# A change to a kernel

A Trainium2 kernel in Tile. Each change is traced through the code before it is run; then its result is given, and at the end why.

## The inputs

From the reference program:

~~~python
D_MODEL = 1024
BATCH = 1
SEQ = 1024
DEPTH = 1
GRID_W = 64
CTX_LEN = 256
D_SSD = D_MODEL
SSD_HEADDIM = 64
SSD_HEADS = D_SSD // SSD_HEADDIM
SSD_GROUPS = 4
SSD_HEADS_PER_GROUP = SSD_HEADS // SSD_GROUPS
SSD_STATE = 128
CONV_W = 5
CHUNK = 128
CONV_DIM = D_SSD + 2 * SSD_GROUPS * SSD_STATE
D_FOURIER = D_MODEL // 2
FOURIER_GROUPS = 4
FOURIER_CH = D_FOURIER // FOURIER_GROUPS
D_MIX = D_SSD + D_FOURIER
D_PROJ = D_SSD + CONV_DIM + 2 * SSD_HEADS + D_FOURIER
N_EXPERT_GROUPS = 4
EXPERTS_PER_GROUP = 8
N_EXPERTS = N_EXPERT_GROUPS * EXPERTS_PER_GROUP
TOP_K_INNER = 2
D_EXPERT = D_MODEL // 2
EXPERT_BLOCK = 128
EPS = 1e-6
kernel_name = 'hybrid_ssd_fourier_hmoe_dit_block'
_drawn_inputs = setup_inputs
def setup_inputs(seed: int = 0) -> dict:
    key = jax.random.key(seed)
    ks = jax.random.split(key, 26)
    f32 = jnp.float32
    def nrm(k, shape, scale):
        return jax.random.normal(k, shape, f32) * scale
    def gain(k, shape):
        return 1.0 + 0.05 * jax.random.normal(k, shape, f32)
    dt0 = jnp.exp(jax.random.uniform(ks[10], (DEPTH, 2, SSD_HEADS), f32,
                                     math.log(1e-3), math.log(1e-1)))
    dt_bias = dt0 + jnp.log(-jnp.expm1(-dt0))
    a_log = jnp.log(jax.random.uniform(ks[11], (DEPTH, 2, SSD_HEADS), f32, 1.0, 16.0))
    return {
        'x': nrm(ks[0], (BATCH, SEQ, D_MODEL), 1.0),
        'c': nrm(ks[1], (BATCH, D_MODEL), 1.0),
        'ctx': nrm(ks[2], (BATCH, CTX_LEN, D_MODEL), 1.0),
        'c_ctx': nrm(ks[3], (D_MODEL,), 1.0),
        'w_mod': nrm(ks[4], (DEPTH, D_MODEL, 6 * D_MODEL), D_MODEL ** -0.5),
        'b_mod': nrm(ks[5], (DEPTH, 6 * D_MODEL), 0.02),
        'norm1': gain(ks[6], (DEPTH, D_MODEL)),
        'w_in': nrm(ks[7], (DEPTH, D_MODEL, D_PROJ), D_MODEL ** -0.5),
        'conv_w': nrm(ks[8], (DEPTH, CONV_W, CONV_DIM), CONV_W ** -0.5),
        'conv_b': nrm(ks[9], (DEPTH, CONV_DIM), 0.02),
        'dt_bias': dt_bias,
        'a_log': a_log,
        'd_skip': gain(ks[12], (DEPTH, SSD_HEADS)),
        'ssd_norm': gain(ks[13], (DEPTH, D_SSD)),
        'w_four': nrm(ks[14], (DEPTH, FOURIER_GROUPS, FOURIER_CH, FOURIER_CH), FOURIER_CH ** -0.5),
        'w_out': nrm(ks[15], (DEPTH, D_MIX, D_MODEL), D_MIX ** -0.5),
        'norm2': gain(ks[16], (DEPTH, D_MODEL)),
        'w_rg': nrm(ks[17], (DEPTH, D_MODEL, N_EXPERT_GROUPS), D_MODEL ** -0.5),
        'b_rg': nrm(ks[18], (DEPTH, N_EXPERT_GROUPS), 0.01),
        'w_re': nrm(ks[19], (DEPTH, N_EXPERT_GROUPS, D_MODEL, EXPERTS_PER_GROUP), D_MODEL ** -0.5),
        'b_re': nrm(ks[20], (DEPTH, N_EXPERT_GROUPS, EXPERTS_PER_GROUP), 0.01),
        'w_eg': nrm(ks[21], (DEPTH, N_EXPERTS, D_MODEL, D_EXPERT), D_MODEL ** -0.5),
        'w_eu': nrm(ks[22], (DEPTH, N_EXPERTS, D_MODEL, D_EXPERT), D_MODEL ** -0.5),
        'w_ed': nrm(ks[23], (DEPTH, N_EXPERTS, D_EXPERT, D_MODEL), D_EXPERT ** -0.5),
        'final_norm': gain(ks[24], (D_MODEL,)),
    }
def setup_inputs(seed=0):
    import zlib
    import numpy as np
    out = dict(_drawn_inputs(seed))
    spreads = {}
    factors = {'d_skip': 5.047, 'b_rg': 3.161, 'b_re': 3.959}
    for name, (base, spread) in spreads.items():
        noise = np.random.default_rng([zlib.crc32(name.encode()), seed]).standard_normal(out[name].shape)
        drawn = base * np.exp(spread * noise) if base else spread * noise
        out[name] = jnp.asarray(drawn.astype(out[name].dtype))
    for name, factor in factors.items():
        out[name] = (out[name] * factor).astype(out[name].dtype)
    return out
~~~

## The kernel

This version passes the check below. Parts that the changes do not touch are left out, as marked.

~~~python
import itertools
from contextlib import ExitStack
import concourse.bass as bass
import concourse.tile as tile
from concourse import mybir
from concourse._compat import with_exitstack
F32 = mybir.dt.float32
F32R = mybir.dt.float32r
I32 = mybir.dt.int32
AF = mybir.ActivationFunctionType
ALU = mybir.AluOpType
AX = mybir.AxisListType
PSUM = bass.MemoryType.PSUM
DRAM = bass.MemoryType.DRAM
P = 128
D = 1024
KT = D // P
L = 1024
LC = 256
NQ = (L + LC) // P
NLAT = L // P
EPS = 1e-6
COL_XS, COL_B, COL_C, COL_DT, COL_F = 1024, 2048, 2560, 3072, 3104
# ... lines 24 to 32 stand in the diff
NRAW = 12
NPRE = (10, 12)
AHEAD = 2
NSPL = 4
XBUFS = {"xe": 5, "ae": 5}
TINY = 1.0e-37
@with_exitstack
def block_kernel(ctx: ExitStack, tc: tile.TileContext, A):
    nc = tc.nc
    V, S, G, T = nc.vector, nc.scalar, nc.gpsimd, nc.tensor
    const = ctx.enter_context(tc.tile_pool(name="const", bufs=1))
    ps = ctx.enter_context(tc.tile_pool(name="ps", bufs=8, space=PSUM))
    dram = ctx.enter_context(tc.tile_pool(name="dram", bufs=1, space=DRAM))
# ... lines 46 to 48 left out
    def row_ap(ap, n, parts=P):
        return bass.AP(tensor=ap.tensor, offset=ap.offset, ap=[[0, parts], [1, n]])
    phase1 = ctx.enter_context(ExitStack())
    wctx = ctx.enter_context(ExitStack())
    stream = wctx.enter_context(tc.tile_pool(name="stream", bufs=2, side="right"))
    begin = ctx.enter_context(ExitStack())
    rows = begin.enter_context(tc.tile_pool(name="rows", bufs=1, side="right"))
    ident0 = rows.tile([P, P], F32, name="ident0")
    nc.scalar.dma_start(ident0, A["k_ident"])
# ... lines 58 to 62 left out
    rows_c = rows.tile([16, P], F32, name="rows_c")
    for i, nm in enumerate(("c", "c_ctx")):
        nc.scalar.dma_start(rows_c[8 * i:8 * i + 8, :],
                            bass.AP(tensor=A[nm].tensor, offset=A[nm].offset, ap=[[P, 8], [1, P]]))
    rows_a = rows.tile([P, P], F32, name="rows_a")
    r = 0
    for nm, n in (("norm1", 8), ("ssd_norm", 8), ("conv_b", 16), ("conv_w", 80), ("b_mod", 16)):
        src = A[nm]
        flat = bass.AP(tensor=src.tensor, offset=src.offset, ap=[[P, n], [1, P]])
        nc.gpsimd.dma_start(rows_a[r:r + n, :], flat)
        r += n
    cols = const.tile([P, 144], F32, name="cols")
    pb = bank()
    T.transpose(pb[:, 0:16], rows_c, ident[:16, :16])
    V.tensor_copy(cols[:, 0:16], pb[:, 0:16])
    sil = const.tile([P, 8, 2], F32, name="sil")
    sil4 = rows.tile([P, 8, 4], F32R, name="sil4")
    th = const.tile([P, 16], F32, name="sil_t")
    S.activation(th, cols[:, 0:16], AF.Tanh, scale=0.5)
    V.scalar_tensor_tensor(th, th, 1.0, cols[:, 0:16], op0=ALU.add, op1=ALU.mult)
# ... lines 83 to 85 left out
    n1_cols = cols[:, 16:24]
    sn_cols = cols[:, 24:32]
    cb_cols = cols[:, 32:48]
    cw_cols = cols[:, 48:128]
    bm_cols = cols[:, 128:144]
# ... lines 91 to 93 left out
    neg_half = const.tile([P, 10], F32, name="neg_half")
    V.memset(neg_half, -0.5)
    ones = const.tile([P, P], F32, name="ones")
    V.memset(ones, 1.0)
    def rsqrt_mean(out, ssq, n, eps, pool):
        t = pool.tile([P, out.shape[1]], F32, name="rs_t", bufs=2)
        V.tensor_scalar(t, ssq, 1.0 / n, eps, op0=ALU.mult, op1=ALU.add)
        G.tensor_tensor(out, t, neg_half[:, : out.shape[1]], op=ALU.pow)
    nc.gpsimd.dma_start(sel4, A["k_sel4"])
    nc.gpsimd.dma_start(tri, A["k_tri"])
    dsk = const.tile([P, 8], F32, name="dsk")
    dsk_all = rows.tile([P, 16], F32, name="dsk_all")
    nc.gpsimd.dma_start(dsk_all, row_ap(A["d_skip"], 16))
    for j in range(2):
        G.tensor_copy(dsk[64 * j:64 * j + 64, :], dsk_all[64 * j:64 * j + 64, j::2])
    x_in = A["x"][0]
    ctx_in = A["ctx"][0]
    w_mod = A["w_mod"][0]
    w_in = A["w_in"][0]
# ... lines 113 to 115 left out
    h_hi = main.tile([P, KT, L], F32R, name="h_hi")
    h_lo = main.tile([P, KT, L], F32R, name="h_lo")
    four_d = dram.tile([4, P, L], F32, name="four_d")
    mod_d = dram.tile([4, D], F32, name="mod_d")
    H0_d = dram.tile([P, 4, 2, 256], F32, name="H0_d")
    order = [(c, P) for g in range(4) for c in (COL_XS + g * 256, COL_XS + g * 256 + P, COL_B + g * P)]
    order.append((COL_DT, 32))
# ... lines 123 to 132 left out
    yb = dram.tile([2 * L, D], F32, name="yb")
    def load_w():
        if nload[0] == len(order):
            return
        col, n = order[nload[0]]
        nload[0] += 1
        i = nload[0] - 20
        if 0 <= i < 2 * NLAT:
            nc.sync.dma_start(yb[i * P:(i + 1) * P], A["k_zero"].to_broadcast([P, D]))
        tag = "wm2" if nload[0] % 2 == 0 and nload[0] < 16 else "w_raw"
        raw = stream.tile([P, KT, P], F32, name="w_raw", tag=tag, bufs=1)
        nc.sync.dma_start(raw[:, :, :n], w_in[:, col:col + n].rearrange("(k p) n -> p k n", p=P))
        hi = stream.tile([P, KT, P], F32R, name="w_hi")
        lo = stream.tile([P, KT, P], F32R, name="w_lo")
        S.activation(hi[:, :, :n], raw[:, :, :n], AF.Copy)
        G.tensor_tensor(lo[:, :, :n], raw[:, :, :n], hi[:, :, :n].bitcast(F32), op=ALU.subtract)
        ready.append((col, hi, lo))
    def next_w(col):
        if not ready:
            load_w()
        c, hi, lo = ready.pop(0)
        assert c == col
        load_w()
        return hi, lo
    def proj(out, w, n, hhi, hlo, t0, t1, step=KT):
        hi, lo = w
        for k in range(KT):
            T.matmul(out, hi[:, k, :n], hhi[:, k, t0:t1], start=(k == 0), stop=False)
            T.matmul(out, hi[:, k, :n], hlo[:, k, t0:t1], start=False, stop=False)
            T.matmul(out, lo[:, k, :n], hhi[:, k, t0:t1], start=False, stop=(k == KT - 1))
# ... lines 163 to 179 left out
    def padded(pool, n, **kw):
        u = pool.tile([P, n + 4], F32, **kw)
        G.memset(u[:, 0:2], 0.0)
        G.memset(u[:, n + 2:n + 4], 0.0)
        return u
    def weave(*parts):
        parts = [[iter(g), w, 0.0] for g, w in parts]
        while parts:
            p = min(parts, key=lambda p: p[2] / p[1])
            try:
                p[2] += next(p[0])
            except StopIteration:
                parts.remove(p)
# ... lines 193 to 198 left out
    def mod_slices(slices):
        if slices[0] == 0:
            rows_b = wk.tile([P, P], F32, name="rows_b", tag="macc")
            for r, src, n in ((0, A["b_mod"][:, 2 * D:], 32), (32, A["norm2"], 8)):
                nc.sync.dma_start(rows_b[r:r + n, :],
                                  bass.AP(tensor=src.tensor, offset=src.offset, ap=[[P, n], [1, P]]))
# ... lines 205 to 209 left out
        def finish(s, acc):
            pt = bank((P, 4))
            for i in range(4):
                T.matmul(pt[:, i:i + 1], acc[:, i * P:(i + 1) * P], ones[:, 0:1], start=True, stop=True)
            cs = slice(4 * s, 4 * s + 4)
            V.tensor_add(mcols[:, cs], pt, bcols[:, cs])
            if s in (4, 5):
                V.scalar_tensor_tensor(mcols[:, cs], mcols[:, cs], 1.0, bcols[:, 4 * s + 16:4 * s + 20],
                                       op0=ALU.add, op1=ALU.mult)
        prev = None
        for s in slices:
            acc = wk.tile([P, MW], F32, name="macc")
            for k in range(0, KT, 2):
                wm = stream.tile([P, 2, MW], F32, name="wm2", tag="wm2", bufs=1)
                nc.sync.dma_start(wm, w_mod[k * P:(k + 2) * P, 2 * D + s * MW:2 * D + (s + 1) * MW]
# ... lines 225 to 231 left out
                if k == 4 and prev:
                    finish(*prev)
# ... lines 234 to 236 left out
        finish(*prev)
# ... lines 238 to 245 left out
    ecs = main.tile([P, 2, NLAT, 16], F32, name="ecs")
    cfx = main.tile([P, 2, NQ, 16], F32, name="cfx")
    nbias = main.tile([P, 2, NLAT, 16], F32, name="nbias")
    csr = main.tile([P, L], F32R, name="csr")
# ... lines 250 to 259 left out
    hc_hi = ctxp.tile([P, KT, LC], F32R, name="hc_hi")
    hc_lo = ctxp.tile([P, KT, LC], F32R, name="hc_lo")
# ... lines 262 to 266 left out
    def load_x(q, src, **kw):
        xt[q] = early.tile([P, D], F32, name=f"xt{q}", **kw)
        nc.sync.dma_start(xt[q], src)
    def norm_in(q0, q1):
        for q in range(q0, q1):
            scr = early.tile([P, D], mybir.dt.bfloat16, name="scr")
            S.activation(scr, xt[q], AF.Square, accum_out=ssq[:, q:q + 1])
        rsqrt_mean(rstd[:, q0:q1], ssq[:, q0:q1], D, EPS, early)
# ... lines 275 to 283 left out
        S.activation(dhi, pt, AF.Identity, bias=bmod[:, j, k:k + 1], scale=amod[:, j, k:k + 1])
# ... lines 285 to 352 left out
    def latent_h():
        for hf in range(2):
# ... lines 355 to 358 left out
            for k in range(KT):
                if hf == 0 and k == 4:
                    norm_in(6, NQ)
                ts = slice(hf * 512, (hf + 1) * 512)
# ... lines 363 to 391 left out
    def dt_path(dp):
# ... lines 393 to 403 left out
        W = NQ * 32
# ... lines 405 to 413 left out
        S.activation(ex, ex, AF.Exp, scale=-1.0)
# ... lines 415 to 427 left out
        V.scalar_tensor_tensor(acc, acc, 2.0, sr, op0=ALU.add, op1=ALU.mult)
# ... lines 429 to 434 left out
        cs, tot = bank((P, W)), bank((P, W))
# ... lines 436 to 466 left out
    def context_states(cw):
        prev = None
        def finish(g, pss):
            h0 = cw.tile([P, 2, 256], F32, name="h0c")
            for d in range(2):
                V.tensor_mul(hv(h0[:, d, :]), hv(pss[0][:, d * 256:(d + 1) * 256]),
                             hb(dec[:, d, 1 if d == 0 else 0, 4 * g:4 * g + 4]))
                V.tensor_add(h0[:, d, :], h0[:, d, :], pss[1][:, d * 256:(d + 1) * 256])
            nc.sync.dma_start(H0_d[:, g], h0)
# ... lines 476 to 492 left out
    def proj_group(g, st):
        st["xs"] = [ga.tile([P, L], F32, name=f"xsT{m}", bufs=2) for m in range(2)]
        st["C"] = ga.tile([P, L], F32, name="CT", bufs=2)
        todo = []
        for col, key in zip(group_cols(g), ("x0", "x1", "B", "C")):
# ... lines 498 to 600 left out
    def ssd_group(g, st):
# ... lines 602 to 676 left out
        def gate(j, m):
# ... lines 678 to 680 left out
            ts = slice(j * 512, (j + 1) * 512)
            yt = wk.tile([P, 512], F32, name="yt")
            V.scalar_tensor_tensor(yt, st["xs"][m][:, ts], dsk[:, 2 * g + m:2 * g + m + 1], pt, op0=ALU.mult,
                                   op1=ALU.add)
# ... lines 685 to 687 left out
        last = NLAT - 1
# ... lines 689 to 735 left out
    ga = ga_ctx.enter_context(tc.tile_pool(name="ga", bufs=1, side="right"))
# ... lines 737 to 756 left out
    late = ctx.enter_context(tc.tile_pool(name="late", bufs=1))
    g2row = late.tile([P, D], F32, name="g2row")
    NTAB = NE + NFIX + NX
    gate_t = late.tile([P, NTAB], F32, name="gate_t")
    tabs = late.tile([P, 2 * NE], F32, name="tabs")
    idx_t = late.tile([P, NTAB], I32, name="idx_t")
    idx_x = late.tile([P, NTAB], I32, name="idx_x")
# ... lines 764 to 777 left out
    raw_pool = moe_ctx.enter_context(tc.tile_pool(name="raw", bufs=1))
    places_free = list(range(NRAW))
    def new_raw(shape, dt=F32):
        n = places_free.pop(0)
        return n, raw_pool.tile(shape, dt, name="e_raw", tag=f"e_raw{n}")
# ... lines 783 to 786 left out
    xb = dram.tile([L, D], F32, name="xb")
    hb2 = dram.tile([L, D], F32, name="hb2")
# ... lines 789 to 796 left out
    def split_wo(j):
        w, raw = wo[j], wo_raw[j]
# ... lines 799 to 831 left out
    mh, reds, rss, x1s, x1Ts, sq2s, parts, acc = {}, {}, {}, {}, {}, {}, {}, {}
# ... lines 833 to 843 left out
        G.tensor_tensor(mlo, mx, mhi.bitcast(F32), op=ALU.subtract)
# ... lines 845 to 885 left out
    xgp = moe_ctx.enter_context(tc.tile_pool(name="xgp", bufs=1, side="right"))
    xgs = [xgp.tile([P, D], F32, name=f"xg{i}") for i in range(2)]
    op = phase2.enter_context(tc.tile_pool(name="op", bufs=1, side="right"))
    ow = phase2.enter_context(tc.tile_pool(name="ow", bufs=2, side="right"))
    wr = op.tile([P, KT, 36], F32, name="wr")
    nc.sync.dma_start(wr[:, :, 0:4], A["w_rg"][0].rearrange("(k p) g -> p k g", p=P))
    for g in range(4):
        nc.sync.dma_start(wr[:, :, 4 + 8 * g:12 + 8 * g], A["w_re"][0, g].rearrange("(k p) e -> p k e", p=P))
    br = op.tile([P, 36], F32, name="br")
    nc.sync.dma_start(br[:, 0:4], row_ap(A["b_rg"], 4))
    nc.sync.dma_start(br[:, 4:36], row_ap(A["b_re"], 32))
    def prep_four(c):
        split_mix(four_d, c, 4, ow)
        x1s[c] = ow.tile([P, D], F32, name="x1", bufs=3)
# ... lines 900 to 907 left out
    for j, nm in ((0, "g1row"), (2, "a2row"), (1, "s2row")):
        row[j] = op.tile([P, D], F32, name=nm)
        with tc.issue_after(last_load.ins):
            nc.sync.dma_start(row[j], mod_d[j:j + 1, :].to_broadcast([P, D]))
    g1row, s2row, a2row = row[0], row[1], row[2]
    mcol = mcols[:, 8:24]
    wra = op.tile([P, KT, 36], F32, name="wra")
    def router_weights():
        V.tensor_tensor(wra, wr, mcol[:, 8:16, None].to_broadcast([P, KT, 36]), op=ALU.mult)
        pt = bank((P, 36))
        for k in range(KT):
            T.matmul(pt, mcol[:, k:k + 1].to_broadcast([P, P]), wr[:, k, :], start=(k == 0), stop=(k == KT - 1))
# ... lines 920 to 923 left out
    for t in xgs:
        G.memset(t, 0.0)
    def mix_in(c, cs, t):
        V.tensor_mul(t, t, g1row[:, cs])
        V.tensor_add(x1s[c][:, cs], x1s[c][:, cs], t)
    MT = 0.65
    def product(units):
        for c, n, part in units:
            if (c, 8) in mh:
                parts[c] = mh.pop((c, 8)) + mh.pop((c, 4))
                sq2s[c] = ow.tile([P, 2], F32, name="sq2", bufs=3)
            ks = range(8, 12) if part else range(0, 8)
            pt = acc[n, part] = bank()
            if (c, n, part) == (NLAT - 1, 1, 1):
                t = ow.tile([P, 512], F32, name="mixt")
                V.tensor_scalar_mul(t, acc[n, 0], rss[c])
                mix_in(c, slice(n * 512, (n + 1) * 512), t)
            for k in ks:
                w = wo[6 * n + k // 2]
                T.matmul(pt, parts[c][k][0], w[:, 0, k % 2], start=(k == ks[0]), stop=False)
                T.matmul(pt, parts[c][k][0], w[:, 1, k % 2], start=False, stop=False)
                T.matmul(pt, parts[c][k][1], w[:, 0, k % 2], start=False, stop=(k == ks[-1]))
                yield MT
            if part:
                cs = slice(n * 512, (n + 1) * 512)
                t = ow.tile([P, 512], F32, name="mixt")
                if (c, n, part) == (NLAT - 1, 1, 1):
                    for i in range(2):
                        ci = slice(n * 512 + i * 256, n * 512 + (i + 1) * 256)
# ... lines 953 to 955 left out
                else:
                    S.activation(t, acc[n, 0], AF.Copy, scale=rss[c])
                    V.tensor_add(t, t, pt)
                    mix_in(c, cs, t)
                S.activation(t, x1s[c][:, cs], AF.Square, accum_out=sq2s[c][:, n:n + 1])
    def second_norm(c):
        ts = slice(c * P, (c + 1) * P)
        x1, sq2 = x1s[c], sq2s[c]
        nc.sync.dma_start(xb[ts, :], x1)
        V.tensor_add(sq2[:, 0:1], sq2[:, 0:1], sq2[:, 1:2])
        rsqrt_mean(sq2[:, 1:2], sq2[:, 0:1], D, EPS, ow)
    def second_mod(c):
        ts = slice(c * P, (c + 1) * P)
        x1, sq2 = x1s[c], sq2s[c]
        h2 = ow.tile([P, D], F32, name="h2", bufs=1)
        V.scalar_tensor_tensor(h2, x1, sq2[:, 1:2], a2row, op0=ALU.mult, op1=ALU.mult)
        h2p = ow.tile([P, D], F32, name="h2p", bufs=1)
        (V if c < NLAT - 1 else G).tensor_tensor(h2p.rearrange("t (k p) -> t p k", p=P),
                                                 h2.rearrange("t (p k) -> t p k", p=P),
                                                 s2row.rearrange("t (p k) -> t p k", p=P), op=ALU.add)
        nc.sync.dma_start(hb2[ts, :], h2p)
    def turn(c, halves=(0, 1)):
        if 0 in halves:
            x1Ts[c] = ow.tile([P, KT, P], F32, name="x1T")
# ... lines 980 to 986 left out
    def router(c, halves=(0, 1)):
# ... lines 988 to 990 left out
        for j in halves:
            for k in range(4 * j, 4 * j + 4):
                T.matmul(pt, x1Ts[c][:, k, :], wra[:, k, :], start=(k == 0), stop=(k == KT - 1))
# ... lines 994 to 1007 left out
        V.tensor_reduce(m, vals, axis=AX.X, op=ALU.max)
        t = rt(n, name + "_t")
        V.tensor_tensor(t, vals, bc(m, n), op=ALU.is_lt)
        V.scalar_tensor_tensor(t, t, 64.0, io(n), op0=ALU.mult, op1=ALU.add)
        ix = rt(1, name + "_i")
        V.tensor_reduce(ix, t, axis=AX.X, op=ALU.min)
        return m, ix
    def token_rows(cs):
        V.tensor_scalar(idx_x[:, cs], idx_t[:, cs], 4 * L - 1 - L, None, op0=ALU.bitwise_and)
    def route(r):
        c0 = 2 * r
        lg = lgs.pop(r)
# ... lines 1020 to 1025 left out
        V.tensor_reduce(pg, eg, axis=AX.X, op=ALU.add)
        V.reciprocal(pg, pg)
        og = rt(4, "og")
        V.tensor_tensor(og, io(4), bc(ig, 4), op=ALU.is_equal)
# ... lines 1030 to 1038 left out
        V.tensor_tensor(o1, io(8), bc(i1, 8), op=ALU.is_equal)
# ... lines 1040 to 1044 left out
        V.tensor_tensor(o2, io(8), bc(i2, 8), op=ALU.is_equal)
        zs = rt(1, "zs")
        V.tensor_reduce(zs, es, axis=AX.X, op=ALU.add)
        V.reciprocal(zs, zs)
        V.tensor_tensor(es, es, bc(zs, 8), op=ALU.mult)
        pj = rt(2, "pj")
        st8 = rt(8, "st8")
        for j, o in enumerate((o1, o2)):
# ... lines 1053 to 1055 left out
        V.tensor_reduce(ps2, pj, axis=AX.X, op=ALU.add)
        V.reciprocal(ps2, ps2)
        V.tensor_tensor(ps2, ps2, pg, op=ALU.mult)
        V.tensor_tensor(gates[:, c0:c0 + 2, :], pj, bc(ps2, 2), op=ALU.mult)
        eid = rt(2, "eid")
        for j, ix in enumerate((i1, i2)):
# ... lines 1062 to 1068 left out
    def places(r):
        c0 = 2 * r
        ohr = oh[:, c0:c0 + 2]
        bothf = boths.pop(r).rearrange("p c e -> p (c e)")
# ... lines 1073 to 1092 left out
    def tables_of(r):
        ohs, rv = slotp.pop(r)
# ... lines 1095 to 1103 left out
    w_g, w_u, w_d = A["w_eg"][0], A["w_eu"][0], A["w_ed"][0]
    def load_part(e, i):
        w = (w_g, w_u, w_d)[i // 2]
        w = w[e] if isinstance(e, int) else w[bass.ds(e, 1)].rearrange("o k n -> (o k) n")
        place, raw = new_raw([P, 4, 512])
        if i < 4:
            load = nc.sync.dma_start(raw, w.rearrange("(p k) n -> p k n", p=P)[:, i % 2 * 4:i % 2 * 4 + 4, :])
        else:
            load = nc.sync.dma_start(raw.rearrange("p (k j) n -> p k (j n)", j=2),
                                     w[i % 2 * 2 * P:(i % 2 + 1) * 2 * P, :].rearrange("(k p) n -> p k n", p=P))
        loads.append(load.ins)
        if len(loads) > AHEAD:
            tc.add_manual_dep(load.ins, loads[-1 - AHEAD].name,
                              mybir.DependencyInfo(mybir.DependencyClass.Sync, mybir.DependencyReason.DATA),
                              reason="loads in flight")
        return place, raw
    steps = [[NE - K0 + e] for e in range(K0)]
    groups = [list(range(K0))]
    few = iter(range(LAST[-1] + 1, NE - K0))
    for r, m in zip(BIG, FEW):
        groups.append(list(range(len(steps), len(steps) + 1 + m)))
        steps += [[r, NE + r] if r < NFIX else [r]] + [[next(few)] for _ in range(m)]
    groups.append(list(range(len(steps), len(steps) + len(LAST))))
    steps += [[r] for r in LAST]
    assert len(steps) == NE
    def units_of(group):
# ... lines 1130 to 1135 stand in the diff
    weights, regs = {}, {}
    def load_ahead(upto=NE, n=None):
        for j in range(len(weights), n or len(seq)):
            st, i = seq[j]
            if st >= upto or not places_free:
                break
            if st >= K0 and st not in regs:
                col = steps[st][0]
                regs[st] = nc.values_load(perm[0:1, col:col + 1], engines=[mybir.EngineType.SP], min_val=0,
# ... lines 1145 to 1150 stand in the diff
    N1 = NLAT - 2
    first_c = [(0, n, part) for part in range(2) for n in range(2)]
    mid_c = [[(c, n, part) for n in range(2) for part in range(2)] for c in range(1, N1)]
    last_c = [(c, n, part) for n in range(2) for c in (N1, N1 + 1) for part in range(2)]
    def end_tile(c):
        second_norm(c)
        if c < NLAT - 1:
            second_mod(c)
        if c + 2 < NLAT:
            prep_ssd(c + 2)
            prep_four(c + 2)
    tasks = []
    def at(t, f, *args):
        tasks.append((t, f, args))
    at(6.5 * MT, prep_rs, 0)
    at(15.5 * MT, router_weights)
    for c in range(N1):
        t = c * CW
        at(t + 20.5 * MT, prep_rs, c + 1)
        t += CW
        at(t + MT, end_tile, c)
        at(t + 8.0, turn, c)
        at(t + 10.5, router, c)
        if c % 2:
            at(t + 10.6, route, c // 2)
            at(t + CW + 8.0, places, c // 2)
            at(t + CW + 13.0, tables_of, c // 2)
    t = N1 * CW
    at(t + 2.0, prep_rs, N1 + 1)
    at(t + 1.5 * CW + MT, end_tile, N1)
    for c, h, dt in ((N1, 0, 0.5), (N1 + 1, 0, 1.0), (N1, 1, 1.5)):
        at(t + dt * CW + 5.0, turn, c, [h])
        at(t + dt * CW + 7.0, router, c, [h])
# ... lines 1184 to 1186 left out
    for dt in itertools.chain(*(product(u) for u in (first_c, *mid_c, last_c))):
        now += dt
        while tasks and tasks[0][0] <= now + 0.01:
            _, f, args = tasks.pop(0)
            f(*args)
    second_norm(NLAT - 1)
    for _, f, args in tasks:
        f(*args)
    nc.sync.dma_start(g2row, mod_d[3:4, :].to_broadcast([P, D]))
    load_ahead(K0, NPRE[0])
    turn(NLAT - 1, [1])
    router(NLAT - 1, [1])
    route(3)
    second_mod(NLAT - 1)
# ... lines 1201 to 1203 left out
    V.tensor_scalar(idx_t[:, NE - K0:NE], tabs[:, 0:K0], sid[:, 1, 0:1], None, op0=ALU.add)
    token_rows(slice(NE - K0, NE))
    V.tensor_copy(gate_t[:, NE - K0:NE], tabs[:, NE:NE + K0])
    phase2.close()
    mp = moe_ctx.enter_context(tc.tile_pool(name="moe", bufs=2))
    def tmp(shape, name, dt=F32):
        return mp.tile(shape, dt, name=name, bufs=1)
    def sums(row, name):
        t = tmp([P, 2, NE], name)
        V.tensor_copy(t[:, 0], row)
        for i, d in enumerate((1, 2, 4, 8, 16)):
            a, b = t[:, i % 2], t[:, (i + 1) % 2]
            V.tensor_copy(b[:, 0:d], a[:, 0:d])
            V.tensor_add(b[:, d:], a[:, d:], a[:, 0:NE - d])
        return t[:, 1]
    def rows_of(col):
# ... lines 1220 to 1233 stand in the diff
        V.scalar_tensor_tensor(key, base[0:NE, NLAT, :], float(NE), iot[0:NE], op0=ALU.mult, op1=ALU.subtract)
        V.tensor_scalar(key[:, 0:K0], iot[0:NE, 0:K0], -1.0, -float(NE), op0=ALU.mult, op1=ALU.add)
        kc, rc = tmp([NE, 1], "rk_kc"), tmp([NE, 1], "rk_rc")
        V.tensor_mul(t, key, eye)
        V.tensor_reduce(kc, t, axis=AX.X, op=ALU.add)
        V.tensor_scalar(t, key, kc, None, op0=ALU.is_gt)
        V.tensor_reduce(rc, t, axis=AX.X, op=ALU.add)
        pm = tmp([NE, NE], "rk_p")
        V.tensor_scalar(pm, iot[0:NE], rc, None, op0=ALU.is_equal)
        pc = tmp([NE, 1], "rk_pc")
        V.tensor_scalar_add(pc, sid[0:NE, 1, 0:1], -2.0 * L)
        pt = bank((NE, 2 * P))
        for i in range(2):
# ... lines 1247 to 1255 left out
        V.tensor_scalar(idx_t[:, 0:n], pp[:, 0:n], sid[:, 1, 0:1], None, op0=ALU.add)
        token_rows(slice(0, n))
# ... lines 1258 to 1260 left out
        for v, g in itertools.groupby([2 * P] * NFIX + ROWS[NFIX:]):
            m = len(list(g))
# ... lines 1263 to 1266 left out
        V.tensor_reduce(cc, cap, axis=AX.X, op=ALU.add)
        return rc, cc
    def more_tables(rc, cc):
        t = tmp
        NO = NFIX + NX
        pr = bank((P, 2 * NE))
        for i, c in enumerate((rc, cc)):
# ... lines 1274 to 1277 left out
        ovi = t([P, NE], "ovi", I32)
        V.tensor_sub(ov, base[:, NLAT, :], rk[:, 1])
        V.tensor_scalar_add(ovi, ov, 127.0)
        V.tensor_scalar(ovi, ovi, 7, None, op0=ALU.arith_shift_right)
# ... lines 1282 to 1287 left out
        V.tensor_scalar_add(pj, sid[0:NX, 1, 0:1], -2.0 * L)
# ... lines 1289 to 1291 left out
        V.tensor_reduce(oc, cmp, axis=AX.X, op=ALU.add)
# ... lines 1293 to 1300 left out
        N2 = NLAT * 2
# ... lines 1302 to 1304 left out
        for i, row in enumerate((rk[:, 0], rk[:, 1], ob)):
# ... lines 1306 to 1308 left out
            xs3.append(x)
# ... lines 1310 to 1312 left out
        bi, bf = t([P, N2], "ovbi", I32), t([P, N2], "ovbf")
        V.tensor_copy(bi, xc)
        V.tensor_scalar(bi, bi, 7, None, op0=ALU.arith_shift_right)
        V.tensor_copy(bf, bi)
        slot = t([P, N2], "ovsl")
        V.scalar_tensor_tensor(slot, bf, -128.0, xc, op0=ALU.mult, op1=ALU.add)
        xq, g2 = t([P, N2], "ovxq"), t([P, N2], "ovg2")
        V.scalar_tensor_tensor(xq, xo, NFIX + 1.0, bf, op0=ALU.add, op1=ALU.add)
        V.scalar_tensor_tensor(xq, bf, 0.0, xq, op0=ALU.is_ge, op1=ALU.mult)
        V.tensor_scalar(g2, xr, float(NFIX), None, op0=ALU.is_lt)
        V.scalar_tensor_tensor(g2, bf, -1.0, g2, op0=ALU.is_equal, op1=ALU.mult)
        V.scalar_tensor_tensor(g2, xr, 1.0, g2, op0=ALU.add, op1=ALU.mult)
# ... lines 1325 to 1330 left out
        for m in range(0, N2, 4):
            px = bank((P, 2 * NO))
            for n in range(m, m + 4):
                ohx = mp.tile([P, NO], F32, name="ohx")
                V.tensor_scalar(ohx, iot[:, 0:NO], xq[:, n:n + 1], None, op0=ALU.is_equal)
                ohs = mp.tile([P, P], F32, name="ohs")
                V.tensor_scalar(ohs, iotp, slot[:, n:n + 1], None, op0=ALU.is_equal)
                rv = mp.tile([P, 2, NO], F32, name="rv")
# ... lines 1339 to 1343 left out
            else:
                V.tensor_copy(acc, px)
            yield
        V.tensor_scalar(idx_t[:, NE:], acc[:, 0:NO], sid[:, 1, 0:1], None, op0=ALU.add)
        token_rows(slice(NE, NTAB))
        V.tensor_copy(gate_t[:, NE:], acc[:, NO:])
    def split(raw, k):
        hi = mp.tile([P, 2, 512], F32R, name="e_hi", bufs=NSPL)
        lo = mp.tile([P, 2, 512], F32R, name="e_lo", bufs=NSPL)
        w = raw[:, k:k + 2, :]
        S.activation(hi, w, AF.Copy)
        V.tensor_tensor(lo, w, hi.bitcast(F32), op=ALU.subtract)
# ... lines 1356 to 1369 stand in the diff
        else:
            hi, lo = new("h", n, F32R), new("l", n, F32R)
        for j in range(0, kt, 4):
            pt = bank((P, 4 * n))
            for i in range(4):
                T.transpose(pt[:, i * n:(i + 1) * n], src[:, (j + i) * P:(j + i + 1) * P], ident[:n, :n])
            pt = pt.rearrange("p (k t) -> p k t", t=n)
            if kind == "one":
                S.activation(whole[:, j:j + 4, :], pt, AF.Copy)
            else:
                S.activation(hi[:, j:j + 4, :], pt, AF.Copy)
                V.tensor_sub(lo[:, j:j + 4, :], pt, hi[:, j:j + 4, :].bitcast(F32))
        return (whole,) if kind == "one" else (hi, lo, whole)
    def mm(out, kind, x, k, w, i, first, last):
        if kind == "one":
            T.matmul(out, x[0][:, k, :], w[:, i, :], start=first, stop=last)
            return
        xh, xl, both = x
        if kind == "three":
            T.matmul(out, xh[:, k, :], w[0][:, i, :], start=first, stop=False)
            T.matmul(out, xh[:, k, :], w[1][:, i, :], start=False, stop=False)
            T.matmul(out, xl[:, k, :], w[0][:, i, :], start=False, stop=last)
            return
        low = lambda: T.matmul(out[0:xh.shape[2]], xh[:, k, :], w[1][:, i, :], start=False, stop=False)
        if last:
            low()
        T.matmul(out, both[:, k, :], w[0][:, i, :], start=first, stop=last)
        if not last:
            low()
    def rows_bank(kind, x):
        return bank(((x[2] if kind == "two" else x[0]).shape[2], 512))
# ... lines 1401 to 1407 left out
    def half_up(kind, xs, st, i0, mid):
        pts = [rows_bank(kind, x) for x in xs]
        for k2 in range(0, KT, 2):
            part = i0 + k2 // 4
            raw = weights[st, part][1]
            w = raw[:, k2 % 4:k2 % 4 + 2, :] if kind == "one" else split(raw, k2 % 4)
            for x, pt in zip(xs, pts):
                for i in range(2):
                    mm(pt, kind, x, k2 + i, w, i, k2 + i == 0, k2 + i == KT - 1)
# ... lines 1417 to 1421 left out
    def down(kind, cols, as_, st, mid):
        if st == NE - 1:
            ys = [mp.tile([P, D], F32, name="e_yl", tag="e_lo", bufs=NSPL)[:rows_of(col)] for col in cols]
        else:
            ys = [mp.tile([P, D], F32, name="e_y", bufs=2)[:rows_of(col)] for col in cols]
        pts = [[rows_bank(kind, a) for a in as_] for _ in range(2)]
        for k in range(4):
            raw = weights[st, 4 + k // 2][1]
            w = raw[:, k % 2 * 2:k % 2 * 2 + 2, :] if kind == "one" else split(raw, k % 2 * 2)
            for n in range(2):
                for a, pt in zip(as_, pts[n]):
                    mm(pt, kind, a, k, w, n, k == 0, k == 3)
# ... lines 1434 to 1437 left out
        for n in range(2):
            ns = slice(n * 512, (n + 1) * 512)
            for col, y, pt in zip(cols, ys, pts[n]):
                m = rows_of(col)
                V.scalar_tensor_tensor(y[:, ns], folded(pt, y[:, ns]), gate_t[:m, col:col + 1], g2row[:m, ns],
                                       op0=ALU.mult, op1=ALU.mult)
        return list(zip(cols, ys))
    def put_rows(dst, idx, col, y, last):
        return G.indirect_dma_start(
            out=dst, out_offset=bass.IndirectOffsetOnAxis(ap=idx[:rows_of(col), col:col + 1], axis=0), in_=y,
            in_offset=None, bounds_check=last, oob_is_err=False)
    def keep_rows(col, y):
        put_rows(yb, idx_t, col, y, 2 * L - 1)
    def up_gate(pg, n):
        t = mp.tile([P, 512], F32, name="e_t", bufs=5)[:n]
        S.activation(t, folded(pg, t), AF.Silu)
        return t
    def up_prod(t, pu):
        n = t.shape[0]
        a = mp.tile([P, 512], F32, name="e_a", tag="e_t", bufs=5)[:n]
        V.tensor_mul(a, t, folded(pu, a))
        return a
    class Expert:
        def __init__(self, st, cols):
            self.st, self.cols, self.kind = st, cols, kind_of(cols)
        def fetch(self):
            self.rows = [gather(c) for c in self.cols]
        def turn_x(self):
            self.xs = [turned(x, self.kind, "xe", KT) for x in self.rows]
        def turn_a(self):
            self.ats = [turned(a, self.kind, "ae", 4) for a in self.as_]
        def unit(self, u, mid):
            if u == 0:
                pg = half_up(self.kind, self.xs, self.st, 0, mid)
                self.ts = [up_gate(p, rows_of(c)) for p, c in zip(pg, self.cols)]
            elif u == 1:
                pu = half_up(self.kind, self.xs, self.st, 2, mid)
                self.as_ = [up_prod(t, p) for t, p in zip(self.ts, pu)]
            else:
                self.ys = down(self.kind, self.cols, self.ats, self.st, mid)
                if self.st != NE - 1:
                    for col, y in self.ys:
                        keep_rows(col, y)
    experts = [Expert(st, cols) for st, cols in enumerate(steps)]
    for st in groups[0]:
        experts[st].fetch()
    xgs.append(mp.tile([P, D], F32, name="xg", bufs=1))
    V.memset(xgs[-1], 0.0)
    for e in range(K0):
        with tc.issue_after(last_gather[0]):
            G.memset(first[:, e:e + 1], e)
        regs[e] = nc.values_load(first[:, e:e + 1], engines=[mybir.EngineType.SP], min_val=0, max_val=NE - 1)
    load_ahead(K0)
    tables = more_tables(*rank_experts())
# ... lines 1492 to 1545 stand in the diff
            held += len(steps[st])
            if held <= len(xgs):
                experts[st].fetch()
            else:
                late.append(experts[st].fetch)
        units = units_of(group)
        at_mid = {}
        for st in group:
            u = units.index((st, 1)) + 1
            at_mid.setdefault(u, []).append(experts[st].turn_a)
        for i, st in enumerate(then):
            at_mid.setdefault(max(len(units) - len(group) + i - 1, 0), []).extend([experts[st].turn_x, *late])
# ... lines 1558 to 1570 stand in the diff
        then = groups[n + 1]
# ... lines 1572 to 1612 stand in the diff
    t = {}
    t["k_ident"] = np.eye(P, dtype=np.float32)
    le = (i[:, None] <= i[None, :])
    t["k_tri"] = np.stack([le, le.T], 1).astype(np.float32)
    t["k_sel4"] = np.tile(np.eye(2, dtype=np.float32), (2, 1))
    t["k_mask"] = (np.stack([~le, ~le.T], 1) * np.float32(-1e30)).astype(np.float32)
    n = np.arange(P)
    ang = 2 * np.pi * (n[:, None] * n[None, :] % P) / P
    t["k_dft"] = (np.stack([np.cos(ang), np.sin(ang)], 1) / np.sqrt(L * P)).astype(np.float32)
    n = np.arange(256)
    tab = np.zeros((4, 2, P, 256))
    for q, (f, odd) in enumerate(((np.cos, 0), (np.cos, 1), (np.sin, 0), (np.sin, 1))):
        tab[q] = f((2 * np.pi / L) * (n[:, None] * (2 * n[None, :] + odd) % L)).reshape(2, P, 256)
# ... lines 1626 to 1630 left out
    tok = np.zeros((P, 2, 2 * NLAT), np.float32)
    tok[:, 0] = np.arange(2 * NLAT) // 2 * P + p + np.arange(2 * NLAT) % 2 * L - 2 * L
    tok[:, 1] = 2 * L + p
    t["k_tok"] = tok
    t["k_zero"] = np.zeros((1, D), np.float32)
    return t
_INS = ["x", "c", "ctx", "c_ctx", "w_mod", "b_mod", "norm1", "w_in", "conv_w", "conv_b", "dt_bias", "a_log",
        "d_skip", "ssd_norm", "w_four", "w_out", "norm2", "w_rg", "b_rg", "w_re", "b_re", "w_eg", "w_eu", "w_ed",
        "final_norm"]
def kernel(**inputs):
# ... lines 1641 to 1645 left out
    arrays.update(_tables())
    A = {}
    feed = {}
    for n, a in arrays.items():
        feed[f"in_{n}"] = a
        A[n] = nc.dram_tensor(f"in_{n}", a.shape, mybir.dt.from_np(a.dtype), kind="ExternalInput").ap()
    A["out"] = nc.dram_tensor("out_0", (1, L, D), F32, kind="ExternalOutput").ap()
    with tile.TileContext(nc) as tc:
        block_kernel(tc, A)
    r = run_bass_kernel_spmd(nc, [feed], core_ids=[0])
    return r.results[0]["out_0"]
~~~

## The check

Each version is built for the chip and then run in the instruction-level simulator with its race detector on. The run must end, and the outputs must be finite and agree with the reference within bounds. A version can fail by a data race, a semaphore race, a deadlock, NaN or inf, wrong values, a read of memory that it has not written, or a refusal by the build. The simulator fills memory that was never written with NaN and refuses most reads of bytes that still belong to an earlier tile. Tile gives a tile its slot at its first write; tiles of one tag take their slots in the order in which the code first writes them, while other ready work may be reordered; a deadlock over slots is found when the kernel is built.

## Change 1, to the kernel above

~~~diff
--- before.py
+++ after.py
@@ -24,9 +24,9 @@
 NE = 32
 K0 = 2
 NFIX = 3
-BIG = (3, 4, 5, 0, 6, 7, 1, 8, 9, 2)
-FEW = (2, 2, 2, 1, 2, 2, 1, 2, 2, 2)
-LAST = (10, 11)
+BIG = (3, 4, 5, 0, 6, 7, 1, 8, 2)
+FEW = (2,) * 9
+LAST = (9, 10, 11)
 ROWS = [128] * 8 + [96] * 4 + [64] * 12 + [32] * 6 + [128] * K0
 TWO = (64, 32)
 NX = 20
@@ -1130,6 +1130,8 @@
         if len(group) == 2:
             b, f = group
             return [(b, 0), (f, 0), (b, 1), (f, 1), (b, 2), (f, 2)]
+        if group == groups[-1]:
+            return [(st, u) for u in range(3) for st in group]
         b, f, f2 = group
         return [(b, 0), (f, 0), (f, 1), (b, 1), (f2, 0), (f2, 1), (b, 2), (f, 2), (f2, 2)]
     seq = [(st, 2 * u + i) for g in groups for st, u in units_of(g) for i in range(2)]
@@ -1145,6 +1147,8 @@
                                           max_val=NE - 1)
             weights[st, i] = load_part(regs.get(st, st), i)
     def done(st, i):
+        if weights[st, i][0] is None:
+            return
         places_free.append(weights[st, i][0])
         load_ahead()
     CW = 24 * MT
@@ -1220,14 +1224,13 @@
         return ROWS[col] if col < NE else P
     last_gather = [None]
     taken = itertools.count()
-    def rows_at(src, idx, n, last=L - 1):
-        xg = xgs[next(taken) % len(xgs)]
+    def rows_at(src, idx, n, xg, last=L - 1):
         i = G.indirect_dma_start(out=xg[:n], out_offset=None, in_=src, bounds_check=last, oob_is_err=False,
                                  in_offset=bass.IndirectOffsetOnAxis(ap=idx[:n], axis=0))
         last_gather[0] = i.ins
         return xg[:n]
     def gather(col):
-        return rows_at(hb2, idx_x[:, col:col + 1], rows_of(col))
+        return rows_at(hb2, idx_x[:, col:col + 1], rows_of(col), xgs[next(taken) % len(xgs)])
     def rank_experts():
         eye = ident[0:NE, 0:NE]
         key, t = tmp([NE, NE], "rk_k"), tmp([NE, NE], "rk_t")
@@ -1356,14 +1359,13 @@
         return hi, lo
     def kind_of(cols):
         return "three" if len(cols) > 1 else "two" if rows_of(cols[0]) in TWO else "one"
-    def turned(src, kind, name, kt):
+    def turned(src, kind, name, kt, whole=None):
         n = src.shape[0]
         def new(part, m, dt):
             t = mp.tile([P, kt, P], dt, name=name + part, tag=name, bufs=XBUFS[name])
             return t.rearrange("p k t -> p (k t)")[:, 0:kt * m].rearrange("p (k t) -> p k t", t=m)
-        whole = None
         if kind == "one":
-            whole = new("w", n, F32)
+            whole = new("w", n, F32) if whole is None else whole
         elif kind == "two":
             whole = new("b", 2 * n, F32R)
             hi, lo = whole[:, :, 0:n], whole[:, :, n:2 * n]
@@ -1492,54 +1494,7 @@
     load_ahead()
     for st in groups[0]:
         experts[st].turn_x()
-    out = A["out"][0]
-    fin_x, fin_y, stores = {}, {}, []
-    fn = []
-    def norm_rows(src, n):
-        o = mp.tile([P, D], F32, name="fin_o", tag="e_hi", bufs=NSPL)[:n]
-        sq2 = mp.tile([P, 2], F32, name="fsq")
-        S.activation(o, src, AF.Square, accum_out=sq2[:n, 0:1])
-        t = mp.tile([P, 1], F32, name="fin_t")[:n]
-        V.tensor_scalar(t, sq2[:n, 0:1], 1.0 / D, EPS, op0=ALU.mult, op1=ALU.add)
-        G.tensor_tensor(sq2[:n, 1:2], t, neg_half[:n, 0:1], op=ALU.pow)
-        V.scalar_tensor_tensor(o, src, sq2[:n, 1:2], fn[0][:n], op0=ALU.mult, op1=ALU.mult)
-        return o
-    def load_fins():
-        if not fn:
-            fn.append(mp.tile([P, D], F32, name="fn", tag="e_lo", bufs=NSPL))
-            nc.sync.dma_start(fn[0], row_ap(A["final_norm"], D))
-        while fin_todo and len(fin_y) < 2 and places_free:
-            c = fin_todo.pop(0)
-            fin_x[c] = mp.tile([P, D], F32, name="fin_x", tag="e_lo", bufs=NSPL)
-            nc.sync.dma_start(fin_x[c], xb[c * P:(c + 1) * P])
-            place, raw = new_raw([P, 2, D])
-            nc.sync.dma_start(raw, yb.rearrange("(j t) n -> t j n", j=2)[c * P:(c + 1) * P])
-            fin_y[c] = raw, place
-    fin_todo = list(range(NLAT))
-    def fin(c):
-        y, place = fin_y.pop(c)
-        x = fin_x.pop(c)
-        V.tensor_add(x, x, y[:, 0])
-        V.tensor_add(x, x, y[:, 1])
-        places_free.append(place)
-        load_fins()
-        stores.append(nc.scalar.dma_start(out[c * P:(c + 1) * P, :], norm_rows(x, P)))
-    def other_rows(col):
-        n = rows_of(col)
-        V.tensor_scalar(idx_o, idx_t[:, col:col + 1], L, None, op0=ALU.bitwise_xor)
-        x = rows_at(xb, idx_x[:, col:col + 1], n)
-        V.tensor_add(x, x, rows_at(yb, idx_o, n, 2 * L - 1))
-        return x
-    def finish(col, y, s):
-        V.tensor_add(s, s, y)
-        put = put_rows(out, idx_x, col, norm_rows(s, rows_of(col)), L - 1)
-        for st in stores:
-            tc.add_manual_dep(put.ins, st.ins.name,
-                              mybir.DependencyInfo(mybir.DependencyClass.Sync, mybir.DependencyReason.DATA),
-                              reason="rows written before")
-        stores[:] = [put]
-    idx_o = late.tile([P, 1], I32, name="idx_o")
-    def run_group(n, group, then, beside=()):
+    def run_group(n, group, then, beside):
         late = []
         held = 0
         for st in then:
@@ -1558,13 +1513,11 @@
             late = []
         for i, (st, u) in enumerate(units):
             def mid():
-                for f in at_mid.get(i, []):
+                for f in [*at_mid.get(i, []), *beside.get((i, 0), [])]:
                     f()
-                if beside:
-                    beside[i][0]()
             experts[st].unit(u, mid)
-            if beside:
-                beside[i][1]()
+            for f in beside.get((i, 1), []):
+                f()
             if n or i > 2:
                 next(tables, None)
     for n, group in enumerate(groups[:-1]):
@@ -1572,41 +1525,123 @@
         if any(len(steps[st]) > 1 for st in then):
             for _ in tables:
                 pass
-        run_group(n, group, then)
+        run_group(n, group, then, {})
     n_more = nc.values_load(noe[0:1, NX:NX + 1], min_val=0, max_val=NX)
-    a, b = (experts[st] for st in groups[-1])
-    sums_of = {}
-    def fins(*cs):
-        return lambda: [fin(c) for c in cs]
-    def others(e):
-        return lambda: sums_of.update({e: other_rows(e.cols[0])})
-    def end_a():
-        finish(*a.ys[0], sums_of[a])
-        others(b)()
-    nothing = fins()
-    with tc.manual_schedule():
-        run_group(len(groups), groups[-1], [], [
-            (nothing, load_fins), (fins(0), fins(1)), (fins(2), fins(3)), (fins(4), fins(5)),
-            (lambda: [fin(6), others(a)()], fins(7)), (end_a, nothing)])
-        finish(*b.ys[0], sums_of[b])
+    class Halves:
+        def __init__(self, e, i):
+            w = (w_g, w_u, w_d)[i // 2][bass.ds(e, 1)].rearrange("o k n -> (o k) n")
+            self.parts = []
+            for j in range(2):
+                t = mp.tile([P, 2, 512], F32, name="e_half", tag="e_hi", bufs=NSPL)
+                if i < 4:
+                    k = i % 2 * 4 + 2 * j
+                    nc.sync.dma_start(t, w.rearrange("(p k) n -> p k n", p=P)[:, k:k + 2, :])
+                else:
+                    k = i % 2 * 2 + j
+                    nc.sync.dma_start(t.rearrange("p k n -> p (k n)"), w[k * P:(k + 1) * P, :])
+                self.parts.append(t)
+        def __getitem__(self, at):
+            return self.parts[at[1].start // 2][:, 0:2, :]
     def more(j):
         with tc.If(n_more > j):
-            if j == 0:
-                keep_rows(*b.ys[0])
             e = nc.values_load(noe[0:1, j:j + 1], min_val=0, max_val=NE - 1)
-            col = NE + NFIX + j
-            weights.update({(NE + j, i): load_part(e, i) for i in range(6)})
-            more_expert = Expert(NE + j, [col])
+            more_expert = Expert(NE + j, [NE + NFIX + j])
             more_expert.fetch()
-            more_expert.turn_x()
+            more_expert.xs = [turned(more_expert.rows[0], "one", "xe", KT, more_x)]
             for u in range(3):
+                weights.update({(NE + j, i): (None, Halves(e, i)) for i in (2 * u, 2 * u + 1)})
                 if u == 2:
-                    more_expert.turn_a()
+                    more_expert.ats = [turned(more_expert.as_[0], "one", "ae", 4, more_a)]
                 more_expert.unit(u, lambda: None)
-            finish(*more_expert.ys[0], other_rows(col))
+                for i in (2 * u, 2 * u + 1):
+                    weights.pop((NE + j, i))
             if j + 1 < NX:
                 more(j + 1)
+    more_x = mp.tile([P, KT, P], F32, name="more_x", tag="xe", bufs=XBUFS["xe"])
+    more_a = mp.tile([P, 4, P], F32, name="more_a", tag="ae", bufs=XBUFS["ae"])
     more(0)
+    out = A["out"][0]
+    fin_rows, stores = {}, []
+    fn = mp.tile([P, D], F32, name="fn", tag="e_lo", bufs=NSPL)
+    def fin_load(c):
+        ts = slice(c * P, (c + 1) * P)
+        fin_rows[c] = [mp.tile([P, D], F32, name=f"fin{i}", tag=t, bufs=b)
+                       for i, (t, b) in enumerate((("xe", XBUFS["xe"]), ("e_hi", NSPL), ("e_lo", NSPL)))]
+        for t, src in zip(fin_rows[c], (xb, yb[0:L], yb[L:2 * L])):
+            nc.sync.dma_start(t, src[ts])
+    def norm_steps(x, o, n, put, *more_rows):
+        for y in more_rows:
+            V.tensor_add(x, x, y)
+        sq2 = mp.tile([P, 3], F32, name="fsq", bufs=3)[:n]
+        S.activation(o, x, AF.Square, accum_out=sq2[:, 0:1])
+        yield
+        V.tensor_scalar(sq2[:, 1:2], sq2[:, 0:1], 1.0 / D, EPS, op0=ALU.mult, op1=ALU.add)
+        G.tensor_tensor(sq2[:, 2:3], sq2[:, 1:2], neg_half[:n, 0:1], op=ALU.pow)
+        yield
+        V.scalar_tensor_tensor(o, x, sq2[:, 2:3], fn[:n], op0=ALU.mult, op1=ALU.mult)
+        put(o)
+        yield
+    running = {}
+    def tick(i):
+        if i < NLAT:
+            x, y, y2 = fin_rows.pop(i)
+            def put(o):
+                stores.append(nc.scalar.dma_start(out[i * P:(i + 1) * P, :], o))
+            running[i] = norm_steps(x, y, P, put, y, y2)
+            next(running[i])
+            if i + 2 < NLAT:
+                fin_load(i + 2)
+        for c in (i - 1, i - 2):
+            if c in running:
+                next(running[c])
+    e_last = [experts[st] for st in groups[-1]]
+    idx_o = late.tile([P, len(LAST)], I32, name="idx_o")
+    sums_of = {}
+    def others(i):
+        col = e_last[i].cols[0]
+        n = rows_of(col)
+        V.tensor_scalar(idx_o[:, i:i + 1], idx_t[:, col:col + 1], L, None, op0=ALU.bitwise_xor)
+        sums_of[i] = [rows_at(xb, idx_x[:, col:col + 1], n, xgs[i % 2 * 2]),
+                      rows_at(yb, idx_o[:, i:i + 1], n, xgs[1], 2 * L - 1)]
+    def sum_others(i):
+        x, y = sums_of[i]
+        V.tensor_add(x, x, y)
+    def finish(i):
+        col, y = e_last[i].ys[0]
+        n = rows_of(col)
+        def put(o):
+            p = put_rows(out, idx_x, col, o, L - 1)
+            for st in stores:
+                tc.add_manual_dep(p.ins, st.ins.name,
+                                  mybir.DependencyInfo(mybir.DependencyClass.Sync, mybir.DependencyReason.DATA),
+                                  reason="rows written before")
+            stores[:] = [p]
+        o = mp.tile([P, D], F32, name="fin_o", tag="e_hi", bufs=NSPL)[:n]
+        running[NLAT + i] = norm_steps(sums_of[i][0], o, n, put, y)
+        next(running[NLAT + i])
+    def first_loads():
+        nc.sync.dma_start(fn, row_ap(A["final_norm"], D))
+        fin_load(0)
+        fin_load(1)
+    def go(f, *args):
+        return lambda: f(*args)
+    def on(i):
+        return lambda: next(running[NLAT + i])
+    beside = {(1, 1): [first_loads], (2, 1): [go(tick, 0)], (3, 0): [go(tick, 1)], (3, 1): [go(tick, 2)],
+              (4, 0): [go(tick, 3)], (4, 1): [go(tick, 4), go(others, 0)], (5, 0): [go(tick, 5)],
+              (5, 1): [go(sum_others, 0)], (6, 0): [go(tick, 6)], (6, 1): [go(tick, 7)],
+              (7, 0): [go(tick, 8), go(others, 1)], (7, 1): [go(tick, 9), go(finish, 0)],
+              (8, 0): [go(sum_others, 1), on(0), go(finish, 1)]}
+    with tc.manual_schedule():
+        run_group(len(groups), groups[-1], [], beside)
+        on(0)()
+        on(1)()
+        others(2)
+        on(1)()
+        sum_others(2)
+        finish(2)
+        on(2)()
+        on(2)()
 def _tables():
     import numpy as np
     i = np.arange(P)
~~~

### Trace

1. The diff, hunk by hunk.
 - Constants: `BIG` has 9 entries, `FEW = (2,) * 9`, `LAST = (9, 10, 11)`.
 - `units_of`: the last group runs unit-major.
 - `done`: returns early when the place is None.
 - `rows_at`: the caller passes the `xgs` tile; `gather` keeps the rotation.
 - `turned`: accepts a ready `whole`.
 - The old `fin` code goes; `run_group` takes a dict `beside`.
 - `more` moves before the last group and uses `Halves` (tag `e_hi`), `more_x` (tag `xe`) and `more_a` (tag `ae`).
 - The new tail has `fin_load` (tags `xe`, `e_hi`, `e_lo`), `norm_steps`, `tick`, `others`, `finish` and the `beside` table, inside `tc.manual_schedule()`.

2. Counts. `steps` holds 2 + 9·(1+2) + 3 = 32, so `assert len(steps) == NE` holds. `few` is range(12, 30), 18 columns for 18 uses. BIG is 0..8 and LAST 9..11, so each column appears once. Columns 9..11 have 96 rows, so `kind_of` gives "one". The last group is steps 29, 30, 31.

3. Last-group units: index 0..2 is u=0, 3..5 is u=1, 6..8 is u=2. `units.index((st, 1)) + 1` puts `turn_a` at mids 4, 5, 6; the uses are units 6, 7, 8. For step 29 that is two units early. For step 31 mid 6 precedes unit 8. With 12 places, all u=0 and u=1 parts (12) can be loading before unit 0, and u=2 parts take the places freed by units 0..2. The weight order closes.

4. Does BIG 0 or 1 with two FEWs overflow `xe`? The "three" expert takes 4 tiles and the two FEWs one each, 6 for 5 slots. The old sequence already met 6 for BIG 2, and the mechanism closes it: the sixth tile's first use is unit 4 of its group, while `f` ends at unit 2 and `b` at unit 3. Those groups are outside `manual_schedule`, where the waiting write can be passed by other ready work.

5. `Halves`. `half_up` takes `raw[:, k2 % 4:k2 % 4 + 2, :]`, so `at[1].start // 2` is 0 or 1. For i=1, j=1, k = 4 + 2 = 6, rows 6 and 7 of each partition's 8, as in `load_part`. For i=5, j=1, k=3, and the [P, 2, 512] tile viewed as 1024 columns gives `w[:, n]` the column half n. Each unit has 4 halves in 4 `e_hi` slots, and the preceding unit's are finished with first. `rows_of` of a column past NE is 128, hence "one", so no `split` competes for `e_hi`.

6. `more_x` [P, 8, 128] is 4 KiB, the size of `xe`. During `more` the three last-group tiles plus `more_x` make 4 of 5. How a slot first written inside an If is released is not in the printed lines.

7. Values in the tail. `unit` calls `keep_rows` for steps 29 and 30, not 31. `others(0)` at (4,1) reads `yb` before step 30's rows exist; a token in both gets a partial sum that is overwritten later, since `others(1)` at (7,0) follows unit 6's `keep_rows`, and `others(2)` follows unit 7's. `put` orders each scatter after `stores`; the puts come in order 0, 1, 2. All eight plain stores are recorded by tick 9, before put 0. The final rows are right.

8. `xgs` reuse: `others(0)` takes tiles 0 and 1, `others(1)` 2 and 1, `others(2)` 0 and 1. Tile 1 is added by `sum_others(0)` at (5,1) before (7,0); tile 0 is last read by the third step of finish 0, before `others(2)`. Closed. `idx_o` has one column per expert, each written before its gather.

9. `fsq` has 3 slots: tick 3 writes number 3 while 1 and 2 live and 0 has ended at tick 2. It fits. `e_lo`: `fn` plus y2 of two or three chunks fits in 4, since y2 dies in the add of its own tick.

10. Does `xe` fit in the tail? Code order: `first_loads` at (1,1) writes fin 0 and fin 1; with the three `xs`, which are read until units 3, 4 and 5 because of the unit-major order, that is 5 of 5. Then (2,1) runs `tick(0)`: `next(running[0])` and `fin_load(2)`, a sixth tile. In code order nothing has been released: `xs` of 29 is read in unit 3, and chunk 0's x is read by the third step, at tick 2. So the first write of the sixth tile stands before every release.

11. `e_hi` at tick 2, (3,1): `fin_load(4)` comes before the loop `for c in (i - 1, i - 2)`. Chunk 0's `o` is its `e_hi` tile, last written and then stored by that loop's third step. Live are chunks 0, 1, 2, 3 in 4 slots, and chunk 4 wants a fifth first. The same recurs at tick 3, with chunks 1 to 4 and a load of 5.

12. Could waiting on the sync queue alone absorb it? Physically, the load of chunk 2 would wait for unit 3 on TensorE, whose weights were already issued, and no cycle appears between queues. But the block is under `tc.manual_schedule()`, which takes the written order away from the reordering that closed step 4. If instructions are placed in code order, the load of chunk 2 cannot get a slot until an instruction placed after it. The removed tail never asked for this: `fn`, the chunk being normed, the next and the new one made exactly 4 `e_lo` tiles. How the builder treats a full tag inside `manual_schedule` is not printed, so certainty is limited.

13. Space: the new tiles reuse existing tags of 4 KiB, and only `fsq` and `idx_o` grow by bytes. The engines are legal: `pow` stays on GpSimd in SBUF, DMAs stay off PSUM.

14. Weighing: values, ordering and indices close. What stays open is step 10, met first, with step 11 a second instance: tiles of a full tag first written before their release, in a hand-ordered block. The forecast is a slot deadlock found at build; a pass remains possible if the builder resolves the wait per queue.

Verdict before the run: it deadlocks (chance of passing: 40 in 100).

### Result

The version passed the check. It also gave the right result on a Trainium2 chip.

## Why change 1 passed

A near version deadlocked:

~~~text
DeadlockException: Deadlock detected!
Tile xew_12042 (needed by I-12024, BassTileConditionalBlock from kernel.py::1547) is waiting for a slot of tag 'xe' of pool 'moe' (bufs=5); only 3 of that tag's slots are held (by xew_11769, xew_11844, xew_11922), but this control-flow block can't start until as many are free as its body uses.
If the tiles on a line above must be live at the same time, raise bufs= for their tag or give some of them another tag.
  line 1687, in kernel: with tile.TileContext(nc) as tc:
~~~

From that version to this one:

~~~diff
--- before.py
+++ after.py
@@ -1360,12 +1360,11 @@
     def kind_of(cols):
         return "three" if len(cols) > 1 else "two" if rows_of(cols[0]) in TWO else "one"
-    def turned(src, kind, name, kt):
+    def turned(src, kind, name, kt, whole=None):
         n = src.shape[0]
         def new(part, m, dt):
             t = mp.tile([P, kt, P], dt, name=name + part, tag=name, bufs=XBUFS[name])
             return t.rearrange("p k t -> p (k t)")[:, 0:kt * m].rearrange("p (k t) -> p k t", t=m)
-        whole = None
         if kind == "one":
-            whole = new("w", n, F32)
+            whole = new("w", n, F32) if whole is None else whole
         elif kind == "two":
             whole = new("b", 2 * n, F32R)
@@ -1549,9 +1548,9 @@
             more_expert = Expert(NE + j, [NE + NFIX + j])
             more_expert.fetch()
-            more_expert.turn_x()
+            more_expert.xs = [turned(more_expert.rows[0], "one", "xe", KT, more_x)]
             for u in range(3):
                 weights.update({(NE + j, i): (None, Halves(e, i)) for i in (2 * u, 2 * u + 1)})
                 if u == 2:
-                    more_expert.turn_a()
+                    more_expert.ats = [turned(more_expert.as_[0], "one", "ae", 4, more_a)]
                 more_expert.unit(u, lambda: None)
                 for i in (2 * u, 2 * u + 1):
@@ -1559,4 +1558,6 @@
             if j + 1 < NX:
                 more(j + 1)
+    more_x = mp.tile([P, KT, P], F32, name="more_x", tag="xe", bufs=XBUFS["xe"])
+    more_a = mp.tile([P, 4, P], F32, name="more_a", tag="ae", bufs=XBUFS["ae"])
     more(0)
     out = A["out"][0]
@@ -1634,7 +1635,7 @@
     with tc.manual_schedule():
         run_group(len(groups), groups[-1], [], beside)
+        on(0)()
         on(1)()
         others(2)
-        on(0)()
         on(1)()
         sum_others(2)
~~~

The place most likely to break is the nested `If` chain of `more(0)`. It now precedes the last group, whose three `turn_x` tiles hold `xe` slots until units 3 to 5, after the chain.

The rule is the message's: a control-flow block "can't start until as many are free as its body uses". The near version called `more_expert.turn_x()` in every level, so the nested body made a new `xe` tile per level, up to `NX = 20`. Three of five slots were held, and their readers come after the block. The two free were too few. How the builder counts the need (likely capped at `bufs`) is not printed.

This version makes `more_x` once, outside the `If`, and passes it as `whole`, so every level reuses one slot: 3 + 1 = 4 of 5. `more_a` does the same for `ae`.

The moved `on(0)()` closes a second fault, which the near version's build never reached (not run). There, `others(2)` refilled `xgs[0]` while expert 0's last step still had to read it as `x`. Here that step comes first.

In the tail, `fin_load(2)` wants a sixth `xe` tile before unit 3 in code order. It can wait on the sync queue, because unit 3 needs no later sync load.

The trace in hindsight. Step 12 went wrong: "If instructions are placed in code order, the load of chunk 2 cannot get a slot until an instruction placed after it." It assumed that `tc.manual_schedule()` turns such a wait into a cycle. Step 12 had itself found that "no cycle appears between queues". Step 3's count shows why: the 12 places hold all u=0 and u=1 parts, and units 0 to 2 free places for the u=2 loads, issued before `tick(0)`. So unit 3 can release its `xe` slot. Step 11's fifth `e_hi` tile likewise waits for chunk 0's norm and its store on the scalar queue. The pass shows that the builder accepts both.

Step 6 counted "4 of 5" correctly but left the `If` open. `more_x` and `more_a` are created outside it, once for all levels, which keeps the need at one slot per tag. Step 8 rightly closed the `xgs` reuse. Step 13 is wrong in one size: `more_a` is [P, 4, P] in F32, so its tag `ae` is 2 KiB per partition, not 4; it still reuses an existing tag, so the space conclusion holds. The slot deadlock that the trace named is absent from the passing version.

To carry over. When a conditional block moves ahead of readers that still hold a pool tag, count the slots held across it against the tiles its whole nested body makes. For a full tag outside such blocks, follow the release through the engine queues for a real cycle before forecasting a deadlock.
